# A change to a kernel

A Trainium2 kernel in raw Bass. Each change is traced through the code before it is run; then its result is given, and at the end why.

## The inputs

From the reference program:

~~~python
D_MODEL = 1024
BATCH = 1
SEQ = 512
DEPTH = 1
DEC_BATCH = 8
DEC_SEQ = 8
PAST_LEN = 1024
PAGE_SIZE = 128
HEAD_DIM = 64
MIX_WIDTH = D_MODEL
GROUP_WIDTH = MIX_WIDTH // 4
N_GROUP_HEADS = GROUP_WIDTH // HEAD_DIM
H_RWKV = N_GROUP_HEADS
H_FOX = N_GROUP_HEADS
H_MOBA = N_GROUP_HEADS
H_SB = N_GROUP_HEADS
H_ATT = H_FOX + H_MOBA + H_SB
RWKV_DECAY_RANK = 64
RWKV_A_RANK = 64
RWKV_GATE_RANK = 128
N_RWKV_COLS = 3 * GROUP_WIDTH + RWKV_DECAY_RANK + RWKV_A_RANK + RWKV_GATE_RANK
N_IN = N_RWKV_COLS + 3 * H_ATT * HEAD_DIM + H_FOX
D_FF = 4 * D_MODEL
MOBA_BLOCK = 256
MOBA_TOPK = 3
Q_BLOCK = 128
MOBA_Q_BLOCK = 64
RMS_EPS = 1e-6
RWKV_GN_EPS = 64e-5
RWKV_DECAY_OFFSET = 0.5
FORGET_BIAS = 3.0
POOL_NUM = 5
POOL_DEN = 4
kernel_name = 'hybrid_rwkv7_fox_moba_stickbreaking_step'
~~~

The reference program's inputs, by name, type and shape:

~~~text
x_prompt: float32 [1, 512, 1024]
x_sample: float32 [8, 8, 1024]
cache_kv: float32 [1, 80, 128, 2, 12, 64]
cache_logf: float32 [1, 80, 128, 4]
state_wkv: float32 [1, 8, 4, 64, 64]
state_shift: float32 [1, 8, 1024]
page_table: int32 [8, 8]
attn_norm: float32 [1, 1024]
w_in: float32 [1, 1024, 3332]
rwkv_mu: float32 [1, 1024]
rwkv_w0: float32 [1, 256]
rwkv_w_up: float32 [1, 64, 256]
rwkv_a0: float32 [1, 256]
rwkv_a_up: float32 [1, 64, 256]
rwkv_g_up: float32 [1, 128, 256]
rwkv_k_k: float32 [1, 256]
rwkv_k_a: float32 [1, 256]
rwkv_r_k: float32 [1, 4, 64]
rwkv_gn_w: float32 [1, 256]
rwkv_gn_b: float32 [1, 256]
q_norm: float32 [1, 8, 64]
k_norm: float32 [1, 8, 64]
b_forget: float32 [1, 4]
w_out: float32 [1, 1024, 1024]
mlp_norm: float32 [1, 1024]
w_mlp_up: float32 [1, 1024, 4096]
w_mlp_down: float32 [1, 4096, 1024]
~~~

## The kernel

This version passes the check below. Parts that the changes do not touch are left out, as marked.

~~~python
from contextlib import ExitStack
import numpy as np
import concourse.bass as bass
from concourse import mybir
F32 = mybir.dt.float32
I32 = mybir.dt.int32
F32R = mybir.dt.float32r
ALU = mybir.AluOpType
ACT = mybir.ActivationFunctionType
AX = mybir.AxisListType
D = 1024
SEQ, DB, DT = 512, 8, 8
NS = DB * DT
T = SEQ + NS
PAST, PAGE = 1024, 128
NPG = PAST // PAGE
HD = 64
H_ATT = 12
AW = H_ATT * HD
N_RW = 1024
DFF = 4 * D
KT = D // 128
CH = 64
NCH = T // CH
TILES = [(i * 128, 128) for i in range(4)] + [(SEQ, NS)]
# ... lines 26 to 34 left out
C_AN, C_MN, C_MU, C_W0, C_A0, C_KK, C_KA, C_RK, C_GW, C_GB, C_QN = 0, 8, 16, 24, 26, 28, 30, 32, 34, 36, 38
C_BM = 44
C_BF = 52
N_PRM = 56
K_ID, K_ONE, K_CAU, K_STR, K_ID64 = 0, 128, 256, 384, 512
K_IOTA = 576
N_CST = 580
R_SU, R_IU, R_LEV, R_L1, R_L1T, R_BM = 0, 576, 1152, 1472, 1536, 1600
N_RC = 2112
S_MASK, S_HB, S_IOTA, S_QBD = 0, 256, 512, 516
N_SC = S_QBD
NG_B = 4
A_FROM = 23
N_W = 3 * 4096 + 64
N_PC = 64
def constants():
    p = np.arange(128)
    cst = np.zeros((128, N_CST), np.float32)
# ... lines 53 to 75 left out
    for g in range(2):
        for strict in range(2):
            seen = (t[None, :] % DT < r[:, None]) if strict else (t[None, :] % DT <= r[:, None])
            ok = (t[None, :] // DT == 4 * g + owner[:, None]) & seen
            c0 = S_MASK + (2 * g + strict) * 64
# ... lines 81 to 88 left out
def build(nc, d, o):
    ctx = ExitStack()
    with ctx:
        def sb(name, shape, dt=F32):
            return ctx.enter_context(nc.sbuf_tensor(name, shape, dt))
        def sem(name):
            return ctx.enter_context(nc.semaphore(name))
        cst = sb("cst", [128, N_CST])
        with ExitStack() as early:
            rcL, prm0, VQL = (early.enter_context(nc.sbuf_tensor(n, shape, dt)) for n, shape, dt in (
                ("rcL", [128, N_RC], F32R), ("prm0", [128, N_PRM], F32), ("VQL", [128, 7680], F32R)))
        rc = sb("rc", [128, N_RC])
        prm = sb("prm", [128, N_PRM])
        VQ = sb("VQ", [128, 7680])
        small = sb("small", [128, 300])
# ... lines 104 to 111 stand in the diff
                ("HM", [128, 8, T]),
                ("QK", [128, 12, T]),
                ("AR", [128, 16, 2 * T])))
        sb("gap", [128, N_W - 3 * 4096])
# ... lines 116 to 125 left out
        U = sb("U", [128, 16 * T], F32R)
# ... lines 127 to 129 left out
        PS = ctx.enter_context(nc.psum_tensor("PS", [128, 8 * 512], F32))
        ident = cst[:, K_ID:K_ID + 128]
# ... lines 132 to 139 left out
        def slot(n):
            if n >= 17:
                return Wf[:, 4096 + (n - 17) * 2 * T:4096 + (n - 16) * 2 * T].rearrange("p (a t) -> p a t", a=2)
            return AR[:, n, :].rearrange("p (a t) -> p a t", a=2)
# ... lines 144 to 152 left out
        pT = ARf[:, 0:8 * T].rearrange("p (a t) -> p a t", a=8)
        xm = ARf[:, 8 * T:16 * T].rearrange("p (a t) -> p a t", a=8)
        xs = ARf[:, 16 * T:16 * T + 5 * D].rearrange("p (t c) -> p t c", t=5)
        reset = AR[:, 14, 0:T]
        knorm = AR[:, 14, T:T + 512]
        sqtmp = AR[:, 15, :].rearrange("p (g c) -> p g c", g=3)
        lora = AR[:, 12, 0:512]
        shift_sb = AR[0:9, 13, 0:N_RW]
        shift0 = small[:, 128:192].rearrange("p (m b) -> p m b", m=8)
# ... lines 162 to 165 left out
        omka = small[:, 12:14]
        qss = small[:, 16:52].rearrange("p (t h) -> p t h", t=6)
# ... lines 168 to 170 left out
        gq = small[:, 116:122]
# ... lines 172 to 222 left out
        Z = [[ARf[:, at2 + x * KEYS:at2 + (x + 1) * KEYS] for x in range(3)], [Zw[:, 0, :], Zw[:, 1, :], X4[:, 0:KEYS]]]
# ... lines 224 to 239 left out
        G = [usf[:, 1664:2176], rc[:, 1600:2112]]
# ... lines 241 to 252 left out
        in_const = sem("in_const")
        in_cst = sem("in_cst")
        in_prm = sem("in_prm")
# ... lines 256 to 267 left out
        v_step = sem("v_step")
# ... lines 269 to 274 left out
        hT_ready = sem("hT_ready")
        p_ps = sem("p_ps")
        p_ready = sem("p_ready")
        qkv_ps = sem("qkv_ps")
        qkv_ev = sem("qkv_ev")
        sq_ready = sem("sq_ready")
        sq_used = sem("sq_used")
        qstd_ready = sem("qstd_ready")
        qk_normed = sem("qk_normed")
        tr_ps = sem("tr_ps")
        tr_ev = sem("tr_ev")
        k_out = sem("k_out")
        xm_ready = sem("xm_ready")
        shift_ps = sem("shift_ps")
        shift_ev = sem("shift_ev")
# ... lines 290 to 293 left out
        kksq_ready = sem("kksq_ready")
        hs_ps = sem("hs_ps")
        hs_ev = sem("hs_ev")
# ... lines 297 to 373 left out
        in_wp = [sem(f"in_wp{i}") for i in range(3)]
# ... lines 375 to 383 left out
        g_hi = sem("g_hi")
        g_lo = sem("g_lo")
# ... lines 386 to 390 left out
        w_in = d["w_in"][0].rearrange("(k p) c -> p k c", p=128)
        w_out = d["w_out"][0].rearrange("(k p) c -> p k c", p=128)
        w_up = d["w_mlp_up"][0].rearrange("(k p) c -> p k c", p=128)
        w_dn = d["w_mlp_down"][0].rearrange("(k p) c -> p k c", p=128)
# ... lines 395 to 408 stand in the diff
        def part(whole, i, low):
            cols = P_COLS[i][1]
            at = (i % 2) * (N_W // 2 + 32) + (0 if low else 8 * cols)
            return whole[:, at:at + 8 * cols].rearrange("p (k c) -> p k c", k=8)
# ... lines 413 to 425 stand in the diff
            n, h = divmod(i, 2)
            return w_out[:, 4 * h:4 * h + 4, n * 512:(n + 1) * 512]
        def four(ap):
# ... lines 429 to 507 left out
        def pair(n, width=2 * 288):
            return PS[:, n * 1024:(n + 1) * 1024].rearrange("p (a t) -> p a t", a=2)[:, :, 0:width // 2]
        def page_at(eng, n):
            return bass.ds(eng.value_load(pt_sb[0:1, n:n + 1], min_val=0, max_val=d["cache_kv"].shape[1] - 1), 1)
        def halves(ap):
            return ap.rearrange("p (a t) -> p a t", a=2)
# ... lines 514 to 569 left out
        KEY_BANK = [(0, 1, 3)[m % 3] if m < 2 * KEYS_AHEAD else m % 2 for m in range(2 * NB_G * NU_K)]
# ... lines 571 to 605 left out
        block = ctx.enter_context(nc.Block())
        @block.sync
        def _(sp):
            for i, (t0, nr) in enumerate(TILES):
                sp.dma_start(xin[0:nr, i, :], xrows(i)).then_inc(in_x[i], 16)
# ... lines 611 to 616 stand in the diff
                c0, cols = P_COLS[i]
                sp.dma_start(piece_raw(i), w_in[:, :, c0:c0 + cols]).then_inc(in_w[i % 2], 16)
            def load_mlp(q):
# ... lines 620 to 625 left out
                        sp.wait_ge(w_hi, done)
                        sp.wait_ge(w_lo, done)
                if q % 11 == 5:
# ... lines 629 to 637 stand in the diff
            sp.dma_start(pt_sb[:, :], d["page_table"].rearrange("(o b) n -> o (b n)", o=1)).then_inc(in_const, 16)
            sp.wait_ge(xT_ps, 5)
            sp.dma_start(lora[:, 0:256], d["lora_wa"]).then_inc(in_lora, 16)
# ... lines 641 to 644 left out
            sp.wait_ge(qkv_ps, 30)
# ... lines 646 to 651 left out
            for h in range(4):
                sp.dma_start(cb[:, h, :], sums_out[h:h + 1, :].to_broadcast([128, SEQ])).then_inc(in_cb, 16)
            sp.wait_ge(in_const, 16 * 2)
# ... lines 655 to 674 left out
            for t in OUT_TILES:
                sp.dma_start(x2[0:TILES[t][1], t, :], xrows(t)).then_inc(in_resid, 16)
# ... lines 677 to 698 left out
        def _(pool):
            ADD = ALU.add
# ... lines 701 to 713 left out
            early = [(r, n) for n in range(8) for r in range(2)]
            def early_sums(progress, counts):
                for c in counts:
# ... lines 717 to 733 stand in the diff
            for rows in (slice(32, 64), slice(64, 128)):
                nc.gpsimd.memset(Call_rows[rows, :], 0.0).then_inc(rows_cleared, 1)
            pool.wait_ge(qkv_ev, 30)
            for i, (t0, nr) in enumerate(TILES):
# ... lines 738 to 753 left out
        def _(pe):
            mm, turn = nc.tensor.matmul, nc.tensor.transpose
            pe.wait_ge(in_cst, 16)
            def turn_row(i):
                t0, nr = TILES[i]
# ... lines 759 to 777 stand in the diff
                mm(out, lH, rL, start=False, stop=False, skip_group_check=skip)
                return mm(out, lL, rH, start=False, stop=stop, skip_group_check=skip)
# ... lines 780 to 797 stand in the diff
                                   (piece_hi(i)[:, k, :], piece_lo(i)[:, k, :]), k == 0, k == KT - 1)
                        continue
                    for rows, c0, c1 in ((slice(0, NS), 0, QH), (slice(64, 64 + NS), QH, QW[g])):
# ... lines 801 to 811 stand in the diff
                for k in range(KT):
# ... lines 813 to 828 stand in the diff
                for t in tiles:
                    t0, nr = TILES[t]
                    r = g * 5 + t
                    pe.wait_ge(qk_normed, r + 1)
                    if r >= 4:
                        pe.wait_ge(tr_ev, r - 3)
                    base = (4 + r % 4) * 512
                    for j in range(3):
                        last = turn(PS[:, base + j * 128:base + j * 128 + nr],
                                    ring[0:nr, g % 2, t, j * 128:(j + 1) * 128], ident[0:nr, 0:nr])
                    last.then_inc(tr_ps, 1)
            def head_sums(j0, slot_n):
                for a in range(2):
                    j = j0 + a
                    if j >= 2:
                        pe.wait_ge(hs_ev, j - 1)
# ... lines 845 to 847 left out
                    last.then_inc(hs_ps, 1)
            def lora_products(a):
                if a == 0:
                    pe.wait_ge(lact, 2)
                    pe.wait_ge(in_lora, 32)
                    pe.wait_ge(shift_ev, 1)
                else:
                    pe.wait_ge(lora_ev, 2 * a)
                for hf in range(2):
                    cols = slice(hf * 288, (hf + 1) * 288)
                    if a == 2:
                        for j in range(2):
                            last = mm(pair(2 + j)[:, hf, :], lora[:, 256 + j * 128:256 + (j + 1) * 128], xm[:, 7, cols],
                                      start=True, stop=True)
                        continue
                    for i, rows in enumerate((slice(0, 64), slice(64, 128))):
# ... lines 864 to 901 stand in the diff
                turn_qk(g - 1, [4])
                tile(g, 3)
# ... lines 904 to 906 left out
            pe.wait_ge(qkv_ev, 30)
# ... lines 908 to 920 left out
            def rwkv_products():
                for kind, A, B in (("LT", 8, 1), ("L", 1, 8), ("ArbT", 8, 4), ("LkT", 3, 1), ("ArkT", 3, 4),
                                   ("Vt", 6, eye), ("KQt", 1, eye), ("BEt", 9, eye), ("KEt", 5, eye)):
                    for a in range(2):
                        base = begin(kind, a)
                        per_chunk(base, a, A, B).then_inc(c_ps, 1)
                        yield
                for lev in range(5):
                    for a in range(2):
                        base = begin(f"W{lev}", a, "L" if lev == 0 else f"dX{lev - 1}", "KEt")
                        pe.wait_ge(ltm_ready, 2 * lev + a + 1)
                        per_chunk(base, a, 3, 2).then_inc(c_ps, 1)
                        yield
                    if lev < 4:
                        for a in range(2):
                            base = begin(f"dX{lev}", a, f"W{lev}")
                            per_chunk(base, a, 8, 5).then_inc(c_ps, 1)
                            yield
                    for a in range(2):
                        base = begin(f"dXT{lev}", a, f"W{lev}")
                        per_chunk(base, a, 5, 8).then_inc(c_ps, 1)
                        yield
                for kind, A, B, after in (("T1", 7, 14, ()), ("HT", 15, 8, ("dXT4",)), ("H", 8, 15, ()), ("G", 8, 9, ("T1",))):
                    for a in range(2):
                        base = begin(kind, a, *after)
                        per_chunk(base, a, A, B).then_inc(c_ps, 1)
                        yield
                for a in range(2):
                    base = begin("MT", a, "H")
                    per_chunk(base, a, 1, 17, range(8)).then_inc(c_ps, 1)
                    yield
                for a in range(2):
                    base = begin("N", a, "G")
# ... lines 954 to 971 left out
                for a in range(2):
                    base = begin("U", a)
# ... lines 974 to 981 left out
                for a in range(2):
                    base = begin("Y", a, "U")
# ... lines 984 to 1285 left out
            def quad(i):
                r, j = i // 4 + 1, i % 4
                X, Z, Y, B = (quad_bank(i, n) for n in range(4))
# ... lines 1289 to 1324 left out
            def down(r):
                def piece(d, banks, fresh, sample=None):
# ... lines 1327 to 1350 left out
                    for h in range(2):
                        split(h)
                        wH, wL = piece_half(WH, r, d, h), piece_half(WL, r, d, h)
                        for t in range(2):
                            bank, c = banks + t, slice(t * 128, (t + 1) * 128)
# ... lines 1356 to 1393 left out
        def _(act):
            steps = [0]
            def link(ins):
                steps[0] += 1
                ins.then_inc(a_step, 1)
                act.wait_ge(a_step, steps[0])
# ... lines 1400 to 1402 left out
            def row_deviation(i):
                t0, nr = TILES[i]
                act.wait_ge(in_x[i], 16)
                f(xs[0:nr, i, :], xin[0:nr, i, :], ACT.Square, accum_out=ssq[0:nr, i:i + 1]).then_inc(squares, 1)
                act.wait_ge(squares, i + 1)
                f(rstd[0:nr, i:i + 1], ssq[0:nr, i:i + 1], ACT.Sqrt, scale=1.0 / D, bias=eps[0:nr]).then_inc(std_ready, 1)
            def split_rows(i):
                t0, nr = TILES[i]
                act.wait_ge(h_f, i + 1)
                if i == 4:
                    f(hs[0], hf[:, 0, 0:6, 0:nr], ACT.Copy)
                    f(hs[1], hf[:, 0, 6:8, 0:nr], ACT.Copy)
                f(HR[:, :, t0:t0 + nr], hf[:, i % 2, :, 0:nr], ACT.Copy).then_inc(h_hi, 1)
            def piece_high(i):
                piece_wait(act, i)
# ... lines 1418 to 1438 stand in the diff
            def take(g, t):
                t0, nr = TILES[t]
                n = N_AT[g, t]
                act.wait_ge(qkv_ps, n + 1)
                if g >= 2 and t == 4:
                    act.wait_ge(tr_ps, 5 * (g - 1))
                    if g >= 4:
                        act.wait_ge((k_out, k_out1)[g - 4], 16 * 5)
                bank = (n % 4) * 512
                dst = ring[0:nr, g % 2, t, :]
                if g == 5:
                    rows, at = (slice(0, nr), QC) if t < 4 else (slice(64, 64 + NS), QC - QH)
                    f(logf[0:nr, 4 * t:4 * t + 4], PS[rows, bank + at:bank + at + 4], ACT.Copy)
                if t < 4:
                    f(dst, PS[0:nr, bank:bank + QC], ACT.Copy).then_inc(qkv_ev, 1)
                else:
                    f(dst[:, 0:QH], PS[0:nr, bank:bank + QH], ACT.Copy)
                    f(dst[:, QH:QC], PS[64:64 + NS, bank:bank + QC - QH], ACT.Copy).then_inc(qkv_ev, 1)
                if g >= 4:
                    return
                r = R_AT[g, t]
                if r >= 3:
                    act.wait_ge(sq_used, r - 2)
                act.wait_ge(qkv_ev, n + 1)
# ... lines 1463 to 1469 stand in the diff
                act.wait_ge(lora_ps, j // 2 + 1)
                if j < 4:
                    c = (C_W0, C_A0)[j % 2] + j // 2
                    dst = halves(slot((8, 9)[j % 2])[:, j // 2, :])
                    f(dst, pair(2 + j % 2), ACT.Sigmoid, bias=prm[:, c:c + 1]).then_inc(lora_ev, 1)
# ... lines 1475 to 1508 stand in the diff
            take(3, 4)
            take(2, 3)
            deviations(2)
            act.wait_ge(hs_ev, 2)
# ... lines 1513 to 1537 left out
            def take_p(u):
# ... lines 1539 to 1541 left out
                for h in range(2):
                    act.wait_ge(pt_ps, 2 * u + h + 1)
                    bank = turned_at(u) + h
                    f(PTp[:, h, 0:nk], PS[:, bank * 512:bank * 512 + nk], ACT.Copy).then_inc(pt_ev, 1)
# ... lines 1546 to 1567 left out
            def take_product(n):
                kind, a = STEPS[n]
                if kind in BY_ACT:
                    dst, scale = BY_ACT[kind]
                    act.wait_ge(c_ps, n + 1)
                    if kind == "GV":
                        act.wait_ge(c_ev, AT["GM", a] + 1 - by_act(AT["GM", a] + 1))
                        f(halves(slot(dst)[:, a, :]), pair(n % 2), ACT.Ln, scale=scale, bias=gneps).then_inc(x_ev, 1)
                    else:
                        f(slot(dst)[:, a, :], PS[:, (n % 2) * 1024:(n % 2) * 1024 + T], ACT.Copy, scale=scale).then_inc(x_ev, 1)
            def take_keys(u):
                for m in (2 * u, 2 * u + 1):
# ... lines 1580 to 1582 left out
                    f(KTr[m % 4], PS[:, KEY_BANK[m] * 512:(KEY_BANK[m] + 1) * 512], ACT.Copy).then_inc(kt_ev, 1)
# ... lines 1584 to 1822 left out
        def _(dve):
            steps = [0]
            def link(ins):
                steps[0] += 1
                ins.then_inc(v_step, 1)
                dve.wait_ge(v_step, steps[0])
            tt, ts, stt = nc.vector.tensor_tensor, nc.vector.tensor_scalar, nc.vector.scalar_tensor_tensor
            copy, red, recip = nc.vector.tensor_copy, nc.vector.tensor_reduce, nc.vector.reciprocal
            ttr = nc.vector.tensor_tensor_reduce
            MUL, ADD, SUB, MAX, MIN = ALU.mult, ALU.add, ALU.subtract, ALU.max, ALU.min
            def col(c):
                return prm[:, c:c + 1]
# ... lines 1835 to 1840 left out
            def scale_input(i):
                t0, nr = TILES[i]
                dve.wait_ge(std_ready, i + 1)
                link(recip(rstd[0:nr, i:i + 1], rstd[0:nr, i:i + 1]))
# ... lines 1845 to 1851 stand in the diff
                tt(hf[:, i % 2, :, 0:nr], PS[:, base:base + 1024].rearrange("p (k t) -> p k t", k=8)[:, :, 0:nr],
                   prm[:, C_AN:C_AN + 8].unsqueeze(2).to_broadcast([128, 8, nr]), MUL).then_inc(h_f, 1)
            def rows_low(i):
                t0, nr = TILES[i]
                dve.wait_ge(h_hi, i + 1)
                for n, k in enumerate((slice(0, 6), slice(6, 8))):
# ... lines 1858 to 1888 stand in the diff
            link(ts(gq, prm[:, C_QN:C_QN + 6], HD ** -0.5, None, MUL))
            def mix(m):
                dve.wait_ge(p_ready, m + 1)
                x, p = xm[:, m, :], pT[:, m, :]
                xs4, ps4 = (z[:, SEQ:].rearrange("p (b t) -> p b t", t=DT) for z in (x, p))
                tt(x[:, 1:SEQ], p[:, 0:SEQ - 1], p[:, 1:SEQ], SUB).then_inc(v_step, 1)
                ts(x[:, 0:1], p[:, 0:1], -1.0, None, MUL).then_inc(v_step, 1)
                tt(xs4[:, :, 1:DT], ps4[:, :, 0:DT - 1], ps4[:, :, 1:DT], SUB).then_inc(v_step, 1)
                tt(xs4[:, :, 0:1], shift0[:, m, :].unsqueeze(2), ps4[:, :, 0:1], SUB).then_inc(v_step, 1)
                steps[0] += 4
                dve.wait_ge(v_step, steps[0])
                ins = stt(x, x, col(C_MU + m), p, MUL, ADD)
                if m == 7:
                    ins.then_inc(xm_ready, 1)
# ... lines 1903 to 1914 stand in the diff
            dve.wait_ge(shift_ps, 1)
            copy(shift_sb, PS[0:9, 2048:3072]).then_inc(shift_ev, 1)
# ... lines 1917 to 1933 stand in the diff
                link(recip(qrs[:, g % 2:g % 2 + 5], qrs[:, g % 2:g % 2 + 5]))
                for t, (t0, nr) in enumerate(TILES):
                    x = ring[0:nr, g % 2, t, 0:nh * HD]
                    x3 = x.rearrange("p (h c) -> p h c", c=HD)
                    ins = tt(x3, x3, qrs[0:nr, deviation_at(g, t), 0:nh].unsqueeze(2).to_broadcast([nr, nh, HD]), MUL)
                    if g >= 2:
                        link(ins)
                        if g == 2 and t == 0:
                            dve.wait_ge(in_kn, 16)
                        ins = tt(x, x, knorm[0:nr, (g - 2) * QC:(g - 2) * QC + nh * HD], MUL)
                    ins.then_inc(qk_normed, 1)
            def take_qk(g, tiles):
                for t in tiles:
                    t0, nr = TILES[t]
                    r = g * 5 + t
                    dve.wait_ge(tr_ps, r + 1)
                    src = PS[:, (4 + r % 4) * 512:(4 + r % 4) * 512 + QC].rearrange("p (j t) -> p j t", j=3)[:, :, 0:nr]
                    c = 3 * (g % 2)
                    if g < 2:
                        ins = tt(qT[:, c:c + 3, t0:t0 + nr], src,
                                 gq[:, c:c + 3].unsqueeze(2).to_broadcast([128, 3, nr]), MUL)
# ... lines 1955 to 1985 stand in the diff
                if a == 0:
# ... lines 1987 to 2002 stand in the diff
                    x = s.rearrange("p (c s) -> p c s", s=w)
                    y = slot(7)[:, a, lo:lo + n * w].rearrange("p (c s) -> p c s", s=w)
                    ins = tt(y, x[:, :, w - 1:w].to_broadcast([128, n, w]), x, SUB)
# ... lines 2006 to 2015 stand in the diff
            sums(3, 0)
            sums(3, 1)
            sums(3, 2)
            take_qk(2, range(5))
            piece_low(7)
            sums(3, 3)
# ... lines 2022 to 2036 left out
            def log_sums(n):
                if n == 0:
                    dve.wait_ge(qkv_ev, 30)
                    lf3 = logf.rearrange("p (t h) -> p t h", h=4)
                    link(tt(lf3, lf3, prm[:, C_BF:C_BF + 4].unsqueeze(1).to_broadcast([128, 5, 4]), ADD))
                    ts(ftmp, logf, -1.0, SP_MAX, MUL, MIN).then_inc(logf_in, 1)
                elif n == 1:
                    dve.wait_ge(logf_a, 1)
                    stt(logf, ftmp, -1.0, logf, MUL, MIN).then_inc(logf_ready, 1)
                    dve.wait_ge(logf_ready, 1)
                    copy(lfx.rearrange("p (b h) -> p b h", b=DB),
                         logf[0:NS, 16:20].unsqueeze(1).to_broadcast([NS, DB, 4])).then_inc(lfx_ready, 1)
                else:
# ... lines 2050 to 2052 left out
                    nc.vector.tensor_tensor_scan(cT, onec[0:4].to_broadcast([4, SEQ]), cT, 0.0, MUL, ADD).then_inc(cT_ready, 1)
# ... lines 2054 to 2061 left out
            def take(kind, a):
                n = AT[kind, a]
                dve.wait_ge(c_ps, n + 1)
                return PS[:, (n % 2) * 1024:(n % 2) * 1024 + T]
# ... lines 2066 to 2070 left out
            def rwkv_steps():
                for kind, dst, m in (("LT", 0, R_SU), ("L", 2, None), ("ArbT", 11, R_IU), ("LkT", 7, R_SU), ("ArkT", 12, R_IU)):
                    for a in range(2):
                        src = take(kind, a)
                        if kind == "L":
                            dve.wait_ge(in_rc, 32)
                            link(tt(chunked(dst)[:, a], r3(src), mask64(R_L1), MUL))
                            tt(chunked(dst)[:, a], id64, chunked(dst)[:, a], SUB).then_inc(c_ev, 1)
# ... lines 2079 to 2510 left out
            def partial_sums(i):
                r, j = i // 4 + 1, i % 4
                X, Z, Y, B = (PS[:, quad_bank(i, n) * 512:quad_bank(i, n) * 512 + 288] for n in range(4))
# ... lines 2514 to 2664 left out
    cst, rc, sc, pcst = constants()
    prm = np.zeros((128, N_PRM), np.float32)
# ... lines 2667 to 2679 left out
    arrays.update(cst=cst, rc=rc, sc=sc, pcst=pcst, prm=prm)
# ... lines 2681 to 2698 left out
~~~

## The check

Each version is built for the chip and then run in the instruction-level simulator with its race detector on. The run must end, and the outputs must be finite and agree with the reference within bounds. A version can fail by a data race, a semaphore race, a deadlock, NaN or inf, wrong values, a read of memory that it has not written, or a refusal by the build. The simulator fills memory that was never written with NaN and refuses most reads of bytes that still belong to an earlier tile.

## Change 1, to the kernel above

~~~diff
--- before.py
+++ after.py
@@ -104,8 +104,8 @@
         pt_sb = sb("pt_sb", [1, DB * NPG], I32)
         pc = sb("pc", [128, 2, 16])
         with ExitStack() as early:
-            WR, HR = (early.enter_context(nc.sbuf_tensor(n, shape, F32R)) for n, shape in (
-                ("WR", [128, N_W]), ("HR", [128, 8, T])))
+            WR, HR, QKR = (early.enter_context(nc.sbuf_tensor(n, shape, F32R)) for n, shape in (
+                ("WR", [128, N_W]), ("HR", [128, 8, T]), ("QKR", [128, 12 * T])))
         with ExitStack() as before:
             W, HM, QK, AR = (before.enter_context(nc.sbuf_tensor(n, shape, F32)) for n, shape in (
                 ("W", [128, N_W]),
@@ -395,14 +395,15 @@
         QC = 384
         QH = QC // 2
         QW = [QC] * 5 + [QC + 4]
-        P_COLS = [(0, QC), (QC, QC), (2 * QC, N_RW - 2 * QC)]
-        P_COLS += [(N_RW + g * QC, QW[g]) for g in range(6)]
-        P_LAST = {0: 3, 1: 6, 2: 8}
-        QKV = [(0, 4)]
-        for g in range(6):
+        P_COLS = [(N_RW, QC), (0, QC), (QC, QC), (2 * QC, N_RW - 2 * QC)]
+        P_COLS += [(N_RW + g * QC, QW[g]) for g in range(1, 6)]
+        P_LAST = {1: 3, 2: 6, 3: 8}
+        P_PARTS = (slice(0, 3), slice(3, 6), slice(6, 8))
+        QKV = [(0, t) for t in range(5)] + [(1, 4)]
+        for g in range(1, 6):
             mine = [(g, t) for t in range(4)]
             if g < 5:
-                mine.insert(2 if g == 0 else 3, (g + 1, 4))
+                mine.insert(3, (g + 1, 4))
             QKV += mine
         N_AT = {x: n for n, x in enumerate(QKV)}
         R_AT = {x: r for r, x in enumerate([x for x in QKV if x[0] < 4])}
@@ -413,13 +414,19 @@
         def piece_raw(i):
             return part(W, i, True)
         def piece_lo(i):
+            if i == 0:
+                return QKR[:, 0:8 * QC].rearrange("p (k c) -> p k c", k=8)
             return part(WR, i, True)
+        def split_count(i, n=2):
+            return 3 * i + n + 1 if i < 2 else 5 + i
         def piece_hi(i):
             return part(WR, i, False)
         def piece_wait(eng, i):
             eng.wait_ge(in_w[i % 2], 16 * (i // 2 if i % 2 == 0 else i // 2 + 1))
         def piece_used(i):
-            return (p_ps, P_LAST[i]) if i < 3 else (qkv_ps, N_AT[i - 3, 3] + 1)
+            if i == 0:
+                return qkv_ps, 5
+            return (p_ps, P_LAST[i]) if i < 4 else (qkv_ps, N_AT[i - 3, 3] + 1)
         def deviation_at(g, t):
             return t + 1 if t < 4 else 5 * (g % 2)
         def w_out_piece(i):
@@ -611,6 +618,10 @@
                 if i == 0:
                     sp.dma_start(cst[:, :], d["cst"]).then_inc(in_cst, 16)
                     sp.dma_start(prm[:, :], d["prm"]).then_inc(in_prm, 16)
+                elif i == 1:
+                    c0, cols = P_COLS[0]
+                    for n, k in enumerate(P_PARTS):
+                        sp.dma_start(piece_raw(0)[:, k, :], w_in[:, k, c0:c0 + cols]).then_inc(in_wp[n], 16)
             def load_piece(i):
                 if i >= 2:
                     sp.wait_ge(*piece_used(i - 2))
@@ -629,9 +640,6 @@
                     sp.wait_ge(tau_step, 16 * 8 * max(q // 11 + 1, 2))
                 landed = in_up[q] if q < 2 else in_raw[q % 2]
                 sp.dma_start(mlp_place(Wraw, q), mlp[q]).then_inc(landed, 16)
-            for n in range(3):
-                cols = slice(n * 128, (n + 1) * 128)
-                sp.dma_start(piece_raw(0)[:, :, cols], w_in[:, :, cols]).then_inc(in_wp[n], 16)
             load_piece(1)
             sp.dma_start(rc[:, 0:RC_KEPT], d["rc"][:, 0:RC_KEPT]).then_inc(in_rc, 16)
             sp.dma_start(small[:, 128:192], d["shift0"]).then_inc(in_const, 16)
@@ -717,17 +725,18 @@
                     pool.wait_ge(progress, c)
                     tau_op(*early[tau_ops[0]])
             early_sums(xT_ps, (5,))
+            early_sums(qkv_ps, (5,))
             early_sums(p_ps, (2, 4, 8))
             pool.wait_ge(shift_ev, 1)
             pool.dma_start(o["shift_prompt"], shift_sb[0:1, :]).then_inc(shift_out, 16)
             pool.dma_start(o["shift_sample"], shift_sb[1:9, :]).then_inc(shift_out, 16)
-            early_sums(qkv_ps, range(2, 16, 2))
+            early_sums(qkv_ps, range(7, 18, 2))
             for g in (2, 3):
                 pool.wait_ge(qk_normed, 5 * (g + 1))
                 for i, (t0, nr) in enumerate(TILES):
                     c0 = (g - 2) * QC
                     pool.dma_start(orows("kv", i, c0, c0 + QC), ring[0:nr, g % 2, i, :]).then_inc((k_out, k_out1)[g - 2], 16)
-                early_sums(qkv_ps, (18, 20) if g == 2 else (24, 26, 28))
+                early_sums(qkv_ps, (19, 21) if g == 2 else (24, 26, 28))
             pool.wait_ge(qkv_ps, 30)
             pool.wait_ge(in_const, 16 * 2)
             load_forgets(pool, 1, in_lfp)
@@ -759,19 +768,11 @@
                 pe.wait_ge(xs_ready, i + 1)
                 if i >= 2:
                     pe.wait_ge(h_f, i - 1)
-                base = (i % 2) * 1024
+                base = 2048 + (i % 2) * 1024
                 for k in range(KT):
                     last = turn(PS[:, base + k * 128:base + k * 128 + nr], xs[0:nr, i, k * 128:(k + 1) * 128],
                                 ident[0:nr, 0:nr])
                 last.then_inc(xT_ps, 1)
-            def keep_busy(n):
-                for _ in range(n):
-                    mm(PS[:, 7 * 512:7 * 512 + 256], ident, cst[:, 0:256], start=True, stop=True)
-            for i in range(3):
-                turn_row(i)
-            keep_busy(2)
-            turn_row(3)
-            keep_busy(4)
             def mm3(out, lhs, rhs, start, stop, skip=False):
                 (lH, lL), (rH, rL) = lhs, rhs
                 mm(out, lH, rH, start=start, stop=False, skip_group_check=skip)
@@ -780,18 +781,21 @@
             def normed(k, t):
                 return HR[:, k, t], hL[k // 6][:, k % 6, t]
             def tile(g, t):
-                n, i = N_AT[g, t], g + 3
+                n, i = N_AT[g, t], g + 3 if g else 0
                 t0, nr = TILES[t]
                 if n >= 4:
                     pe.wait_ge(qkv_ev, n - 3)
-                if n == 2:
+                if n == 6:
                     pe.wait_ge(p_ready, 8)
                 bank = (n % 4) * 512
-                if t == 4:
+                if g == 0:
+                    pe.wait_ge(hT_ready, t + 1)
+                    pe.wait_ge(g_lo, 3)
+                elif t == 4:
                     piece_wait(pe, i)
                 elif t == 0:
-                    pe.wait_ge(g_hi, 3 + i)
-                    pe.wait_ge(g_lo, 3 + i)
+                    pe.wait_ge(g_hi, split_count(i))
+                    pe.wait_ge(g_lo, split_count(i))
                 for k in range(KT):
                     if t < 4:
                         last = mm3(PS[:, bank:bank + QW[g]], normed(k, slice(t0, t0 + nr)),
@@ -801,11 +805,28 @@
                         last = mm(PS[rows, bank:bank + c1 - c0], hs[k // 6][:, k % 6, :], piece_raw(i)[:, k, c0:c1],
                                   start=(k == 0), stop=(k == KT - 1), skip_group_check=True)
                 last.then_inc(qkv_ps, 1)
+            def first_tile():
+                t = slice(0, 128)
+                out = PS[:, 0:QC]
+                pe.wait_ge(hT_ready, 1)
+                for n, ks in enumerate(P_PARTS):
+                    pe.wait_ge(g_hi, n + 1)
+                    for k in range(ks.start, ks.stop):
+                        high, low = normed(k, t)
+                        mm(out, high, piece_hi(0)[:, k, :], start=(k == 0), stop=False)
+                        mm(out, low, piece_hi(0)[:, k, :], start=False, stop=False)
+                for n, ks in enumerate(P_PARTS):
+                    pe.wait_ge(g_lo, n + 1)
+                    for k in range(ks.start, ks.stop):
+                        last = mm(out, normed(k, t)[0], piece_lo(0)[:, k, :], start=False, stop=(k == KT - 1))
+                last.then_inc(qkv_ps, 1)
             def mixed_half(m, a):
-                i, c = m // 3, slice((m % 3) * 128, (m % 3 + 1) * 128)
+                i, c = m // 3 + 1, slice((m % 3) * 128, (m % 3 + 1) * 128)
                 if m < 3 or m % 3 == 0:
-                    pe.wait_ge(g_hi, m + 1 if m < 3 else 3 + i)
-                    pe.wait_ge(g_lo, m + 1 if m < 3 else 3 + i)
+                    pe.wait_ge(g_hi, split_count(i, m % 3))
+                    pe.wait_ge(g_lo, split_count(i, m % 3))
+                if m == 2:
+                    pe.wait_ge(qkv_ev, 4)
                 if m >= 3:
                     pe.wait_ge(p_ready, m - 2)
                 out = pair((m + 1) % 3 + 1)
@@ -813,16 +834,19 @@
                     last = mm3(out[:, a, :], (piece_hi(i)[:, k, c], piece_lo(i)[:, k, c]),
                                normed(k, slice(a * 288, (a + 1) * 288)), k == 0, k == KT - 1)
                 return last
-            pe.wait_ge(hT_ready, 3)
-            mixed_half(0, 0)
+            turn_row(0)
+            turn_row(1)
+            first_tile()
+            turn_row(2)
+            tile(0, 1)
+            turn_row(3)
+            tile(0, 2)
             turn_row(4)
-            mixed_half(1, 0)
-            pe.wait_ge(hT_ready, 5)
-            mixed_half(0, 1).then_inc(p_ps, 1)
-            mixed_half(1, 1).then_inc(p_ps, 1)
-            for m in range(2, 8):
+            tile(0, 3)
+            tile(0, 4)
+            for m in range(8):
                 if m == 7:
-                    tile(0, 4)
+                    tile(1, 4)
                 mixed_half(m, 0)
                 mixed_half(m, 1).then_inc(p_ps, 1)
             def turn_qk(g, tiles):
@@ -864,38 +888,34 @@
                         last = mm(pair(2 + i)[:, hf, :], lora[rows, a * 128:(a + 1) * 128], xm[rows, 6, cols],
                                   start=True, stop=True)
                 last.then_inc(lora_ps, 1)
-            tile(0, 0)
+            tile(1, 0)
             pe.wait_ge(p_ready, 8)
             for m in range(8):
                 last = turn(PS[0:9, 2048 + m * 128:2048 + (m + 1) * 128], pT[:, m, SEQ - 1:T:DT], ident)
             last.then_inc(shift_ps, 1)
-            tile(0, 1)
-            tile(1, 4)
-            for a, x in enumerate(((0, 2), (0, 3), (1, 0))):
+            tile(1, 1)
+            for a, x in enumerate(((1, 2), (2, 4), (1, 3))):
                 lora_products(a)
                 tile(*x)
-            tile(1, 1)
             pe.wait_ge(lora_ev, 6)
             turn_qk(0, range(4))
-            tile(1, 2)
+            tile(2, 0)
             turn_qk(0, [4])
-            tile(2, 4)
-            tile(1, 3)
-            tile(2, 0)
+            tile(2, 1)
             pe.wait_ge(kksq_ready, 1)
             pe.wait_ge(tr_ev, 5)
             head_sums(0, 12)
-            tile(2, 1)
+            tile(2, 2)
             pe.wait_ge(bonus_in, 1)
             head_sums(2, 13)
-            tile(2, 2)
+            tile(3, 4)
+            tile(2, 3)
             pe.wait_ge(hs_ev, 4)
             turn_qk(1, range(4))
-            tile(3, 4)
+            tile(3, 0)
             turn_qk(1, [4])
-            tile(2, 3)
             for g in (3, 4):
-                for t in range(3):
+                for t in range(4 - g, 3):
                     tile(g, t)
                 turn_qk(g - 1, range(4))
                 tile(g + 1, 4)
@@ -1418,21 +1438,11 @@
                 f(piece_hi(i), piece_raw(i), ACT.Copy).then_inc(g_hi, 1)
             def first_high(n):
                 act.wait_ge(in_wp[n], 16)
+                f(piece_hi(0)[:, P_PARTS[n], :], piece_raw(0)[:, P_PARTS[n], :], ACT.Copy).then_inc(g_hi, 1)
+            def second_high(n):
+                piece_wait(act, 1)
                 c = slice(n * 128, (n + 1) * 128)
-                f(piece_hi(0)[:, :, c], piece_raw(0)[:, :, c], ACT.Copy).then_inc(g_hi, 1)
-            for i in range(3):
-                row_deviation(i)
-            split_rows(0)
-            row_deviation(3)
-            split_rows(1)
-            row_deviation(4)
-            first_high(0)
-            split_rows(2)
-            first_high(1)
-            split_rows(3)
-            split_rows(4)
-            first_high(2)
-            piece_high(1)
+                f(piece_hi(1)[:, :, c], piece_raw(1)[:, :, c], ACT.Copy).then_inc(g_hi, 1)
             def take_mixed(m):
                 act.wait_ge(p_ps, m + 1)
                 f(halves(pT[:, m, :]), pair((m + 1) % 3 + 1), ACT.Copy).then_inc(p_ready, 1)
@@ -1463,7 +1473,7 @@
                 nh = (6, 2)[g % 2]
                 f(sqtmp[0:nr, r % 3, 0:nh * HD], ring[0:nr, g % 2, t, 0:nh * HD], ACT.Square).then_inc(sq_ready, 1)
             def deviations(g):
-                act.wait_ge(sq_used, R_AT[g, 3] + 1)
+                act.wait_ge(sq_used, max(R_AT[g, t] for t in range(5)) + 1)
                 c = g % 2
                 f(qrs[:, c:c + 5], qss[:, c:c + 5], ACT.Sqrt, scale=1.0 / HD, bias=eps).then_inc(qstd_ready, 1)
             def take_lora(j):
@@ -1475,34 +1485,50 @@
                 else:
                     dst = halves(slot(10)[:, j % 2, :])
                     f(dst, pair(2 + j % 2), ACT.Copy).then_inc(lora_ev, 1)
-            for m in range(5):
+            row_deviation(0)
+            row_deviation(1)
+            first_high(0)
+            split_rows(0)
+            first_high(1)
+            first_high(2)
+            split_rows(1)
+            row_deviation(2)
+            row_deviation(3)
+            row_deviation(4)
+            take(0, 0)
+            split_rows(2)
+            take(0, 1)
+            split_rows(3)
+            second_high(0)
+            take(0, 2)
+            split_rows(4)
+            second_high(1)
+            second_high(2)
+            take(0, 3)
+            take(0, 4)
+            deviations(0)
+            take_mixed(0)
+            piece_high(2)
+            for m in range(1, 4):
                 take_mixed(m)
-            piece_high(2)
-            take_mixed(5)
-            take_mixed(6)
             piece_high(3)
-            take(0, 4)
+            for m in range(4, 7):
+                take_mixed(m)
+            piece_high(4)
+            take(1, 4)
             take_mixed(7)
-            take(0, 0)
+            take(1, 0)
             act.wait_ge(xm_ready, 1)
             f(xm[0:64, 6, :], xm[0:64, 6, :], ACT.Tanh).then_inc(lact, 1)
             f(xm[:, 7, :], xm[:, 7, :], ACT.Sigmoid).then_inc(lact, 1)
-            take(0, 1)
-            piece_high(4)
-            take(1, 4)
-            for j, x in ((0, (0, 2)), (2, (0, 3)), (4, (1, 0))):
+            take(1, 1)
+            piece_high(5)
+            for j, x in ((0, (1, 2)), (2, (2, 4)), (4, (1, 3))):
                 take_lora(j)
                 take_lora(j + 1)
-                if j == 4:
-                    deviations(0)
                 take(*x)
-            take(1, 1)
-            piece_high(5)
-            take(1, 2)
-            take(2, 4)
-            take(1, 3)
+            take(2, 0)
             deviations(1)
-            take(2, 0)
             take(2, 1)
             piece_high(6)
             take(2, 2)
@@ -1845,7 +1871,7 @@
                 ts(xs[0:nr, i, :], xin[0:nr, i, :], rstd[0:nr, i:i + 1], None, MUL).then_inc(xs_ready, 1)
             def take_turned(i):
                 t0, nr = TILES[i]
-                base = (i % 2) * 1024
+                base = 2048 + (i % 2) * 1024
                 dve.wait_ge(xT_ps, i + 1)
                 if i >= 2:
                     dve.wait_ge(hT_ready, i - 1)
@@ -1858,31 +1884,56 @@
                     ins = tt(hL[n][:, :, t0:t0 + nr], hf[:, i % 2, k, 0:nr], HR[:, k, t0:t0 + nr].bitcast(F32), SUB)
                 ins.then_inc(hT_ready, 1)
             def piece_low(i):
-                dve.wait_ge(g_hi, 3 + i)
-                if i >= 3:
+                dve.wait_ge(g_hi, split_count(i))
+                if i >= 4:
                     dve.wait_ge(qkv_ps, N_AT[i - 3, 4] + 1)
                 tt(piece_lo(i), piece_raw(i), piece_hi(i).bitcast(F32), SUB).then_inc(g_lo, 1)
             def first_low(n):
                 dve.wait_ge(g_hi, n + 1)
+                k = P_PARTS[n]
+                tt(piece_lo(0)[:, k, :], piece_raw(0)[:, k, :], piece_hi(0)[:, k, :].bitcast(F32), SUB).then_inc(g_lo, 1)
+            def second_low(n):
+                dve.wait_ge(g_hi, split_count(1, n))
                 c = slice(n * 128, (n + 1) * 128)
-                tt(piece_lo(0)[:, :, c], piece_raw(0)[:, :, c], piece_hi(0)[:, :, c].bitcast(F32), SUB).then_inc(g_lo, 1)
+                tt(piece_lo(1)[:, :, c], piece_raw(1)[:, :, c], piece_hi(1)[:, :, c].bitcast(F32), SUB).then_inc(g_lo, 1)
+            def sums(g, t):
+                nr = TILES[t][1]
+                nh = (6, 2)[g % 2]
+                if t == 4 and g >= 2:
+                    dve.wait_ge(qstd_ready, g - 1)
+                elif t < 4 and g >= 1:
+                    dve.wait_ge(qstd_ready, g)
+                r = R_AT[g, t]
+                dve.wait_ge(sq_ready, r + 1)
+                red(qss[0:nr, deviation_at(g, t), 0:nh], sqtmp[0:nr, r % 3, 0:nh * HD].rearrange("p (h c) -> p h c", c=HD),
+                    AX.X, ADD).then_inc(sq_used, 1)
             dve.wait_ge(in_prm, 16)
-            for i in range(4):
-                scale_input(i)
-                if i:
-                    take_turned(i - 1)
-                if i >= 2:
-                    rows_low(i - 2)
+            scale_input(0)
+            take_turned(0)
+            scale_input(1)
             first_low(0)
+            rows_low(0)
+            take_turned(1)
+            first_low(1)
+            scale_input(2)
+            first_low(2)
+            rows_low(1)
+            take_turned(2)
+            scale_input(3)
             rows_low(2)
+            sums(0, 0)
+            take_turned(3)
             scale_input(4)
-            first_low(1)
-            take_turned(3)
+            rows_low(3)
+            sums(0, 1)
+            second_low(0)
             take_turned(4)
-            rows_low(3)
             rows_low(4)
-            first_low(2)
-            piece_low(1)
+            second_low(1)
+            second_low(2)
+            sums(0, 2)
+            sums(0, 3)
+            sums(0, 4)
             dve.wait_ge(in_const, 16 * 2)
             ts(omka, prm[:, C_KA:C_KA + 2], -1.0, 1.0, MUL, ADD).then_inc(v_step, 1)
             steps[0] += 1
@@ -1903,12 +1954,14 @@
                 else:
                     ins.then_inc(v_step, 1)
                     steps[0] += 1
-            for m in range(5):
+            mix(0)
+            piece_low(2)
+            for m in range(1, 4):
                 mix(m)
-            piece_low(2)
-            mix(5)
-            mix(6)
             piece_low(3)
+            for m in range(4, 7):
+                mix(m)
+            piece_low(4)
             mix(7)
             dve.wait_ge(xm_ready, 1)
             dve.wait_ge(v_step, steps[0])
@@ -1917,17 +1970,6 @@
             link(nc.vector.memset(reset, 1.0))
             link(nc.vector.memset(reset[:, 0:SEQ:CH], 0.0))
             link(nc.vector.memset(reset[:, SEQ:T:DT], 0.0))
-            def sums(g, t):
-                nr = TILES[t][1]
-                nh = (6, 2)[g % 2]
-                if t == 4 and g >= 2:
-                    dve.wait_ge(qstd_ready, g - 1)
-                elif t < 4 and g >= 1:
-                    dve.wait_ge(qstd_ready, g)
-                r = R_AT[g, t]
-                dve.wait_ge(sq_ready, r + 1)
-                red(qss[0:nr, deviation_at(g, t), 0:nh], sqtmp[0:nr, r % 3, 0:nh * HD].rearrange("p (h c) -> p h c", c=HD),
-                    AX.X, ADD).then_inc(sq_used, 1)
             def norm_scale(g):
                 nh = (6, 2)[g % 2]
                 dve.wait_ge(qstd_ready, g + 1)
@@ -1955,31 +1997,31 @@
                     else:
                         ins = copy(kT[:, c:c + 3, t0:t0 + nr], src)
                     ins.then_inc(tr_ev, 1)
-            for x in ((0, 4), (0, 0), (0, 1)):
+            norm_scale(0)
+            for x in ((1, 4), (1, 0), (1, 1), (1, 2)):
                 sums(*x)
-            piece_low(4)
-            for x in ((1, 4), (0, 2), (0, 3)):
-                sums(*x)
-            norm_scale(0)
-            sums(1, 0)
-            take_qk(0, range(4))
+            piece_low(5)
+            sums(2, 4)
             dve.wait_ge(lora_ev, 6)
             link(ts(slot(8), slot(8), DECAY, None, MUL))
             for a in range(2):
                 link(nc.vector.tensor_tensor_scan(slot(0)[:, a, :], reset, slot(8)[:, a, :], 0.0, MUL, ADD))
+            take_qk(0, range(4))
+            sums(1, 3)
             for a in range(2):
                 link(ts(slot(11)[:, a, :], slot(5)[:, a, :], col(C_KK + a), None, MUL))
             tt(slot(12), slot(11), slot(11), MUL).then_inc(kksq_ready, 1)
-            sums(1, 1)
-            piece_low(5)
             take_qk(0, [4])
-            sums(1, 2)
-            sums(2, 4)
-            sums(1, 3)
+            sums(2, 0)
             dve.wait_ge(shift_out, 32)
             for a in range(2):
                 link(ts(slot(13)[:, a, :], slot(9)[:, a, :], col(C_KA + a), omka[:, a:a + 1], MUL, ADD))
             link(tt(slot(5), slot(5), slot(13), MUL))
+            for a in range(2):
+                dve.wait_ge(hs_ps, a + 1)
+                if a == 0:
+                    dve.wait_ge(kksq_ready, 1)
+                ts(halves(slot(12)[:, a, :]), pair(2 + a), 1e-24, None, MAX).then_inc(hs_ev, 1)
             link(tt(slot(13), slot(4), slot(5), MUL))
             for a in range(2):
                 ins = ts(slot(13)[:, a, :], slot(13)[:, a, :], col(C_RK + a), None, MUL)
@@ -1987,16 +2029,14 @@
                     link(ins)
             ins.then_inc(bonus_in, 1)
             norm_scale(1)
-            for a in range(2):
-                dve.wait_ge(hs_ps, a + 1)
-                if a == 0:
-                    dve.wait_ge(kksq_ready, 1)
-                ts(halves(slot(12)[:, a, :]), pair(2 + a), 1e-24, None, MAX).then_inc(hs_ev, 1)
-            sums(2, 0)
+            sums(2, 1)
             for a in range(2):
                 dve.wait_ge(hs_ps, 3 + a)
                 tt(halves(slot(13)[:, a, :]), pair(2 + a), halves(slot(6)[:, a, :]), MUL).then_inc(hs_ev, 1)
+            sums(2, 2)
+            piece_low(6)
             link(tt(slot(1), slot(0), slot(8), SUB))
+            take_qk(1, range(4))
             for a in range(2):
                 for s, n, w in ((slot(0)[:, a, 0:SEQ], 8, CH), (slot(0)[:, a, SEQ:T], 8, DT)):
                     lo = 0 if w == CH else SEQ
@@ -2006,10 +2046,7 @@
                     if a == 0 or w == CH:
                         link(ins)
             ins.then_inc(exp_in, 1)
-            sums(2, 1)
-            sums(2, 2)
-            take_qk(1, range(5))
-            piece_low(6)
+            take_qk(1, [4])
             sums(3, 4)
             sums(2, 3)
             norm_scale(2)
~~~

### Trace

1. The hunks in order.
- Allocation: adds QKR, F32R, [128, 12*T], after WR and HR in the early stack.
- Tables: piece 0 becomes group 0's columns and the mixed columns become pieces 1..3. P_COLS, P_LAST, P_PARTS, QKV, `split_count`, `piece_lo(0)` and `piece_used(0)` change.
- SP: piece 0 is loaded in three k parts on in_wp[0..2], after the x tile 1 load.
- Pool: new early_sums thresholds.
- PE: turn_row moves to banks 4-7; keep_busy goes; `first_tile` and new waits in `tile` and `mixed_half` appear; the tiles, lora products, turns and head sums ahead of the loop over g = 3, 4 are reordered among one another.
- ACT: `first_high` works by k, `second_high` is new, `deviations` has a new threshold, and the takes are reordered.
- DVE: take_turned base moves; new lows; `sums` is moved; sums, norms, turned copies and head sums are reordered.

2. Order table. QKV is (0,0)..(0,4) = 0..4, (1,4)=5, (1,0)=6, (1,1)=7, (1,2)=8, (2,4)=9, (1,3)=10, (2,0)=11, (2,1)=12, (2,2)=13, (3,4)=14, (2,3)=15, (3,0)..(3,2)=16..18, (4,4)=19, (3,3)=20, and on to 29. That is 30 entries, which agrees with `qkv_ps, 30`. PE issues tile(1,2), tile(2,4), tile(1,3), then tile(2,0), (2,1), (2,2), (3,4), (2,3), (3,0), and the loop starts g=3 at t = 4-3 = 1. This matches the table. The ACT takes and DVE sums also follow it.

3. QKR. WR and HR have the sizes of W and HM, so QKR lies over QK. `piece_lo(0)` takes columns 0..3071 of 6912. Does it keep raw piece 0 for tile(0,4)? Yes: raw is W 0..3071 and high is WR 3072..6143, so the low part no longer overwrites raw. Whether another early buffer lies in QK is decided by layout lines left out.

4. Split counts. ACT increments g_hi in the order first_high 0..2 (1..3), second_high 0..2 (4..6), piece_high(2) (7), (3) (8). `split_count` gives 3*i+n+1 for i<2 and 5+i after: 3, 4..6, 7, 8. DVE increments g_lo in the same order. mixed_half m=0 waits for 4, m=2 for 6, m=3 for 7 and m=6 for 8. These agree.

5. First phase, for a cycle. PE: turn_row(0), turn_row(1), first_tile (hT_ready 1, g_hi 3, g_lo 3). DVE reaches first_low(2) after scale_input(2), which needs std_ready 3. ACT gives that after split_rows(1), which needs h_f 2 from take_turned(1), already issued on DVE. Then turn_row(2), take_turned(2), and ACT's take(0,0) on qkv_ps 1 before split_rows(2). tile(0,1) needs hT_ready 2, from rows_low(1), which precedes take_turned(2). The last trip: tile(0,2) needs hT_ready 3 from rows_low(2); turn_row(4) needs xs_ready 5; take_turned(4) and rows_low(4) follow; tile(0,4) waits hT_ready 5 and qkv_ev 1. ACT take(0,3) has r=3 and waits sq_used 1; take(0,4) waits 2; deviations(0) waits 5, which DVE gives with `sums(0, 4)`. This phase runs through.

6. PSUM banks. turn_row uses banks 4-5 and 6-7; tiles use n%4. mixed m=0 uses pair(2), banks 4-5, last read by take_turned(4), and hT_ready 5 in tile(0,4) covers that. m=2 uses pair(1), banks 2-3, and waits `qkv_ev, 4`, so tiles n=2 and n=3 are evacuated. tile n=6 in bank 2 waits `p_ready, 8`. No overlap is left among these.

7. Piece reloads. load_piece(2) waits qkv_ps 5, when all of group 0 is finished, and piece 4 waits p_ps 6. `piece_low(4)` waits N_AT[1,4]+1 = 6, and PE issues tile(1,4) before mixed 7, so mix(7) is not needed first. These close.

8. The lora stretch. PE:
`for a, x in enumerate(((1, 2), (2, 4), (1, 3))):` runs lora_products(a) and then the tile. Next come `pe.wait_ge(lora_ev, 6)`, `turn_qk(0, range(4))`, tile(2,0), `turn_qk(0, [4])`.
ACT:
`for j, x in ((0, (1, 2)), (2, (2, 4)), (4, (1, 3))):` runs take_lora(j), take_lora(j + 1), take(*x).
On the second trip ACT has issued take_lora(0)..(3), so lora_ev reaches 4, and calls take(2,4).

9. What does take(2,4) wait for? The unchanged lines are `if g >= 2 and t == 4:` and `act.wait_ge(tr_ps, 5 * (g - 1))`, so tr_ps >= 5. This guards ring[:, 0, 4], which held group 0's sample rows. tr_ps rises only by `last.then_inc(tr_ps, 1)`, once per tile in `turn_qk`. Its fifth increment is turn_qk(0, [4]).

10. Can PE reach that turn without ACT? On PE, lora_products(2) waits lora_ev 2*2 = 4, which is met. tile(1,3), n=10, waits qkv_ev 7, which is met once take(1,0), n=6, is done. It also needs g_hi and g_lo only at t=0. PE then stands at `pe.wait_ge(lora_ev, 6)`. The fifth and sixth lora_ev increments are take_lora(4) and take_lora(5), on the third ACT trip, behind take(2,4).

11. The cycle is therefore: ACT waits at take(2,4) for tr_ps 5; PE waits for lora_ev 6 before its first turn_qk, with tr_ps at 0; only ACT can raise lora_ev. Each engine's waits are met in its own program order, and no other printed line increments lora_ev or tr_ps. DVE cannot help: it stops at `sums(2, 4)`, whose sq_ready 10 comes from take(2,4) itself. In the version before, turn_qk(0, range(4)) and turn_qk(0, [4]) stood before tile(2,4) on PE, and take(2,4) stood after all six take_lora calls, so the same wait was satisfiable there.

12. Remaining places. early_sums counts: 1+1+3+6+2+3 = 16, the length of `early`. For qrs, deviations(1) waits sq_used 11, which DVE gives after norm_scale(0). Nothing printed fails before step 11.

13. Weighing. The wait cycle at take(2,4) holds on every schedule and does not depend on timing. The hidden QK layout could hold an earlier conflict, but no printed line shows one. The forecast is that the kernel stops with ACT on tr_ps, PE on lora_ev and DVE on sq_ready.

Verdict before the run: it deadlocks (chance of passing: 2 in 100).

### Result

The version deadlocked.

~~~text
DeadlockException: Deadlock detected!
simulate(): machine quiescent with 11 timeline(s) still parked — deadlock:
  Core 0: ACT waits for PE, PE waits for ACT.
  Core 0: ACT is stuck at I-10720 (Activation, kernel.py:1465): tr_ps (Sem131) is 0 and must be >= 5. PE I-3978 (Matmult, kernel.py:861) would add 1, but comes 3 instructions after I-3975, where PE is stuck; 19 more instructions would add to it.
  Core 0: PE is stuck at I-3975 (EventSemaphore, just before kernel.py:861): lora_ev (Sem140) is 4 and must be >= 6. ACT I-10726 (Activation, kernel.py:1487) would add 1, but comes 4 instructions after I-10720, where ACT is stuck; 1 more instruction would add to it.
  Core 0: DVE is stuck at I-12441 (TensorReduce, kernel.py:1908): sq_ready (Sem127) is 9 and must be >= 10. ACT I-10724 (Activation, kernel.py:1474) would add 1, but comes 3 instructions after I-10720, where ACT is stuck; 10 more instructions would add to it.
  Core 0: PL is stuck at I-2675 (EventSemaphore, just before kernel.py:719): qkv_ps (Sem125) is 11 and must be
~~~

## Trying a fix

Step 11 found this cycle: ACT's tr_ps 0 against 5, PE's lora_ev 4 against 6, DVE's sq_ready 9 against 10. The Pool line is cut. Repair: `take(2, 4)` must follow `take_lora(5)`, and `sums(2, 4)` must follow the `tr_ev` that the fifth turn needs.

~~~diff
--- before.py
+++ after.py
@@ -1524,8 +1524,9 @@
             take(1, 1)
             piece_high(5)
-            for j, x in ((0, (1, 2)), (2, (2, 4)), (4, (1, 3))):
+            for j, taken in ((0, ((1, 2),)), (2, ()), (4, ((2, 4), (1, 3)))):
                 take_lora(j)
                 take_lora(j + 1)
-                take(*x)
+                for x in taken:
+                    take(*x)
             take(2, 0)
             deviations(1)
@@ -2002,5 +2003,4 @@
                 sums(*x)
             piece_low(5)
-            sums(2, 4)
             dve.wait_ge(lora_ev, 6)
             link(ts(slot(8), slot(8), DECAY, None, MUL))
@@ -2008,4 +2008,5 @@
                 link(nc.vector.tensor_tensor_scan(slot(0)[:, a, :], reset, slot(8)[:, a, :], 0.0, MUL, ADD))
             take_qk(0, range(4))
+            sums(2, 4)
             sums(1, 3)
             for a in range(2):
~~~

ACT then raises lora_ev to 6 before waiting for tr_ps 5. PE's tile(1,3) and tile(2,0) need only qkv_ev 7 and 8, already given. DVE's take_qk raises tr_ev before sums(2,4), so the fifth turn can run. QKV order and PSUM banks stay unchanged, and take(2,4) still precedes take(2,0). The main risk is a race in the left-out layout, such as early buffers over QK, that the deadlock hid; a pass is likelier than not. Chance of passing: 77 in 100.

The patched version passed the check.

The pass confirms that the reported cycle of ACT and PE is gone, and with it the second one, through DVE, that is named below; DVE's wait for sq_ready 10 is not part of the first. The patched version was not run on a chip. The patch cures: the guard on ring stays. It gives up only the place between `take_lora(3)` and `take_lora(4)` that change 1 gave `take(2, 4)` on ACT, and the earlier place of `sums(2, 4)` on DVE. "`take(2, 4)` must follow `take_lora(5)`" holds only while the lora products precede the turns on PE; earlier turns could break the reported cycle too. The DVE move, needed by the printed waits, was not tested alone. The try's "need only" leaves out that tile(2,0), at t=0, also waits for g_hi 10 and g_lo 10; `piece_high(5)` and `piece_low(5)` give them, and both stand ahead of the moved calls.

## Why change 1 failed

The deciding rule comes from the code: a wait in an in-order program must not stand ahead of work in that same program on which its increment depends, directly or through other engines. Before change 1, both group 0 `turn_qk` calls preceded tile(2,4) on PE, and both `take_qk(0, ...)` calls preceded `sums(2, 4)` on DVE. A chip would hang too (not run): the Trainium skill's hang guide names unsatisfiable waits as a cause.

The trace in hindsight. The forecast of a deadlock was right. Steps 8 to 11 decided it, and the message confirms them. Step 11 shows DVE only as blocked. Moving ACT's take alone would have left a second cycle, by the printed waits: the fifth turn waits for tr_ev 1, which DVE gives in `take_qk(0, range(4))`, then behind `sums(2, 4)`. Step 3 left the QK overlay to left-out layout lines; the stop at the lora loop shows that the first phase of step 5 ran through, and the patched version met no failure in QKR.

To carry over. When tiles are reordered across engines, recheck every wait inside the moved call, unchanged reuse guards included: find the increment it needs, and make sure the engine giving it is not first waiting, directly or through another engine, for something the blocked engine issues later.
